# Ordering of the Pool engine's setup writes to the attention bias tile in `attention_and_output`

A Trainium2 kernel in raw Bass, reviewed for correctness before it was run.

## The reference

~~~python
import jax, jax.numpy as jnp
from jax import lax
import numpy as np
D_MODEL = 1024
BATCH = 1
SEQ = 2048
DEPTH = 1
DEC_BATCH = 8
DEC_SEQ = 16
PAST_LEN = 128
CHUNK = 64
D_MIX = D_MODEL
D_A = D_MIX // 2
D_B = D_MIX - D_A
N_GROUPS_A = 4
GROUP_DIM_A = D_A // N_GROUPS_A
GMLP_CHUNK = 128
N_HEADS_B = 8
HEAD_DIM_B = D_B // N_HEADS_B
LEFT_CHUNKS = 8
BAND = (LEFT_CHUNKS + 1) * CHUNK
MAX_REL = 128
N_REL = 2 * MAX_REL + 1
D_IN = 3 * D_A + 4 * D_B
ALPHA = (2 * DEPTH) ** 0.25
BETA = (8 * DEPTH) ** -0.25
LN_EPS = 1e-5
kernel_name = "hybrid_gmlp_bandattn_stream_step"
def _layernorm(x, g, b):
    xf = x.astype(jnp.float32)
    mu = jnp.mean(xf, axis=-1, keepdims=True)
    var = jnp.mean(jnp.square(xf - mu), axis=-1, keepdims=True)
    return ((xf - mu) * lax.rsqrt(var + LN_EPS) * g.astype(jnp.float32) + b.astype(jnp.float32)).astype(x.dtype)
def _project(x, w_in, ln_v_g, ln_v_b):
    h = jnp.einsum('bsd,de->bse', x, w_in)
    o = np.cumsum([0, D_A, D_A, D_A, D_B, D_B, D_B, D_B])
    u_a = jax.nn.gelu(h[..., o[0]:o[1]], approximate=False)
    v_a = _layernorm(jax.nn.gelu(h[..., o[1]:o[2]], approximate=False), ln_v_g, ln_v_b)
    z_a = h[..., o[2]:o[3]]
    q = h[..., o[3]:o[4]]
    k = h[..., o[4]:o[5]]
    v_b = h[..., o[5]:o[6]]
    z_b = h[..., o[6]:o[7]]
    return u_a, v_a, z_a, q, k, v_b, z_b
def _sgu_prompt(u, v, w_s, b_s):
    b, s, _ = v.shape
    vc = v.reshape(b, s // GMLP_CHUNK, GMLP_CHUNK, N_GROUPS_A, GROUP_DIM_A)
    mix = jnp.einsum('gts,bnsgc->bntgc', jnp.tril(w_s), vc) + b_s.T[None, None, :, :, None]
    return u * mix.reshape(b, s, D_A)
def _sgu_sample(u, v, w_s, b_s):
    b, n, _ = v.shape
    wm = jnp.tril(w_s)[:, :n, :n]
    vc = v.reshape(b, n, N_GROUPS_A, GROUP_DIM_A)
    mix = jnp.einsum('gts,bsgc->btgc', wm, vc) + b_s[:, :n].T[None, :, :, None]
    return u * mix.reshape(b, n, D_A)
def _rel_bias(table, n_q, n_past, n_k):
    d = jnp.arange(n_q)[:, None] + n_past - jnp.arange(n_k)[None, :]
    idx = jnp.clip(d, -MAX_REL, MAX_REL) + MAX_REL
    return table[:, idx].astype(jnp.float32)
def _band_attn_prompt(q, k, v, rel_table):
    b, s, _ = q.shape
    nc = s // CHUNK
    shp = (b, nc, CHUNK, N_HEADS_B, HEAD_DIM_B)
    qc, kc, vc = q.reshape(shp), k.reshape(shp), v.reshape(shp)
    pad = ((0, 0), (LEFT_CHUNKS, 0), (0, 0), (0, 0), (0, 0))
    kp, vp = jnp.pad(kc, pad), jnp.pad(vc, pad)
    kb = jnp.concatenate([kp[:, o:o + nc] for o in range(LEFT_CHUNKS + 1)], axis=2)
    vb = jnp.concatenate([vp[:, o:o + nc] for o in range(LEFT_CHUNKS + 1)], axis=2)
    src_chunk = jnp.arange(nc)[:, None] - LEFT_CHUNKS + jnp.arange(LEFT_CHUNKS + 1)[None, :]
    valid = jnp.repeat(src_chunk >= 0, CHUNK, axis=1)
    bias = _rel_bias(rel_table, CHUNK, BAND - CHUNK, BAND)
    scores = jnp.einsum('bnqhd,bnkhd->bnhqk', qc, kb).astype(jnp.float32) * (HEAD_DIM_B ** -0.5) + bias[None, None]
    scores = jnp.where(valid[None, :, None, None, :], scores, -jnp.inf)
    p = jax.nn.softmax(scores, axis=-1).astype(v.dtype)
    o = jnp.einsum('bnhqk,bnkhd->bnqhd', p, vb)
    return o.reshape(b, s, D_B), kc.reshape(b, s, N_HEADS_B, HEAD_DIM_B), vc.reshape(b, s, N_HEADS_B, HEAD_DIM_B)
def _band_attn_sample(q, k, v, ck, cv, rel_table):
    b, n, _ = q.shape
    n_past = ck.shape[1]
    shp = (b, n, N_HEADS_B, HEAD_DIM_B)
    qh, kh, vh = q.reshape(shp), k.reshape(shp), v.reshape(shp)
    k_all = jnp.concatenate([ck.astype(kh.dtype), kh], axis=1)
    v_all = jnp.concatenate([cv.astype(vh.dtype), vh], axis=1)
    bias = _rel_bias(rel_table, n, n_past, n_past + n)
    scores = jnp.einsum('bqhd,bkhd->bhqk', qh, k_all).astype(jnp.float32) * (HEAD_DIM_B ** -0.5) + bias[None]
    p = jax.nn.softmax(scores, axis=-1).astype(v.dtype)
    o = jnp.einsum('bhqk,bkhd->bqhd', p, v_all)
    return o.reshape(b, n, D_B), kh, vh
def _merge(x, a_out, z_a, b_out, z_b, w_out, g, bb):
    y = jnp.concatenate([a_out * jax.nn.silu(z_a), b_out * jax.nn.silu(z_b)], axis=-1)
    out = jnp.einsum('bse,ed->bsd', y, w_out)
    return _layernorm(ALPHA * x + out, g, bb)
def setup_inputs(seed: int = 0) -> dict:
    key = jax.random.key(seed)
    ks = jax.random.split(key, 13)
    kv_past = min(LEFT_CHUNKS * CHUNK, PAST_LEN)
    def nrm(k, shape):
        return jax.random.normal(k, shape, jnp.float32)
    return {
        'x_prompt': nrm(ks[0], (BATCH, SEQ, D_MODEL)),
        'x_sample': nrm(ks[1], (DEC_BATCH, DEC_SEQ, D_MODEL)),
        'cache_k': nrm(ks[2], (DEPTH, DEC_BATCH, kv_past, N_HEADS_B, HEAD_DIM_B)),
        'cache_v': nrm(ks[3], (DEPTH, DEC_BATCH, kv_past, N_HEADS_B, HEAD_DIM_B)),
        'w_in': nrm(ks[4], (DEPTH, D_MODEL, D_IN)) * (D_MODEL ** -0.5),
        'w_sgu': nrm(ks[5], (DEPTH, N_GROUPS_A, GMLP_CHUNK, GMLP_CHUNK)) * (GMLP_CHUNK ** -0.5),
        'b_sgu': 1.0 + 0.1 * nrm(ks[6], (DEPTH, N_GROUPS_A, GMLP_CHUNK)),
        'ln_v_g': 1.0 + 0.1 * nrm(ks[7], (DEPTH, D_A)),
        'ln_v_b': 0.02 * nrm(ks[8], (DEPTH, D_A)),
        'rel_bias': 0.2 * nrm(ks[9], (DEPTH, N_HEADS_B, N_REL)),
        'w_out': nrm(ks[10], (DEPTH, D_MIX, D_MODEL)) * (D_MIX ** -0.5 * BETA),
        'ln_g': 1.0 + 0.1 * nrm(ks[11], (DEPTH, D_MODEL)),
        'ln_b': 0.02 * nrm(ks[12], (DEPTH, D_MODEL)),
    }
def reference(x_prompt, x_sample, cache_k, cache_v, w_in, w_sgu, b_sgu, ln_v_g, ln_v_b, rel_bias, w_out, ln_g, ln_b):
    xp, xs = x_prompt, x_sample
    keep = min(LEFT_CHUNKS * CHUNK, xp.shape[1])
    kp_l, vp_l, ks_l, vs_l, gv_l = [], [], [], [], []
    for l in range(DEPTH):
        u_a, v_a, z_a, q, k, v_b, z_b = _project(xp, w_in[l], ln_v_g[l], ln_v_b[l])
        a_out = _sgu_prompt(u_a, v_a, w_sgu[l], b_sgu[l])
        b_out, kh, vh = _band_attn_prompt(q, k, v_b, rel_bias[l])
        kp_l.append(kh[:, -keep:])
        vp_l.append(vh[:, -keep:])
        xp = _merge(xp, a_out, z_a, b_out, z_b, w_out[l], ln_g[l], ln_b[l])
        u_a, v_a, z_a, q, k, v_b, z_b = _project(xs, w_in[l], ln_v_g[l], ln_v_b[l])
        a_out = _sgu_sample(u_a, v_a, w_sgu[l], b_sgu[l])
        b_out, kh, vh = _band_attn_sample(q, k, v_b, cache_k[l], cache_v[l], rel_bias[l])
        ks_l.append(kh)
        vs_l.append(vh)
        gv_l.append(v_a)
        xs = _merge(xs, a_out, z_a, b_out, z_b, w_out[l], ln_g[l], ln_b[l])
    k_prompt_new = jnp.stack(kp_l)
    v_prompt_new = jnp.stack(vp_l)
    k_sample_new = jnp.stack(ks_l)
    v_sample_new = jnp.stack(vs_l)
    gmlp_v_sample_new = jnp.stack(gv_l)
    return (xp, xs, k_prompt_new, v_prompt_new, k_sample_new, v_sample_new, gmlp_v_sample_new)
_drawn_inputs = setup_inputs
def setup_inputs(seed=0):
    import zlib
    import numpy as np
    out = dict(_drawn_inputs(seed))
    spreads = {}
    factors = {'b_sgu': 4.051, 'ln_v_b': 2.957, 'rel_bias': 8.0, 'ln_b': 2.906}
    for name, (base, spread) in spreads.items():
        noise = np.random.default_rng([zlib.crc32(name.encode()), seed]).standard_normal(out[name].shape)
        drawn = base * np.exp(spread * noise) if base else spread * noise
        out[name] = __import__('jax').numpy.asarray(drawn.astype(out[name].dtype))
    for name, factor in factors.items():
        out[name] = (out[name] * factor).astype(out[name].dtype)
    return out
~~~

## The kernel before

This version failed with a data race:

~~~text
RaceCondition: Serialization hazard (Pool instruction with Q7 core 0 writing SBUF partitions 64-79 then Pool instruction with Q7 core 4 writing SBUF partitions 64-79): the earlier instruction is Pool instruction #80 and engine Pool is only synchronized with Pool instructions through #79 when the current instruction issues; two Q7 cores both reading, or both writing, the same 16 SBUF partitions at the same time can corrupt data and hang the Pool engine (seen on trn2 hardware). Make the Pool engine wait for the earlier instruction's completion before it issues the current one.
Earlier instruction:
I-3007 :  PL Memset wait:S[far_ready]>=1 out=[dt.float32@bias_set+204800:[[3200, 64], [1, 64]]] mode=Const constant=2137108966  update:S[far_ready]++1
Current instruction:
I-3008 :  PL Memset out=[dt.float32@bias_set+384:[[3200, 128], [1, 128]]] mode=Const constant=2137108966  update:S[far_ready]++1
~~~

Parts that the change does not touch are left out, as marked.

~~~python
import numpy as np
import concourse.bass as bass
from concourse import mybir
from contextlib import ExitStack
P = 128
D = 1024
KC = D // P
SEQ = 2048
SB, SN = 8, 16
T = SEQ + SB * SN
TILES = T // P
PTILES = SEQ // P
GRP = 4
HD = 64
HEADS = 8
PAST = 128
SKEYS = PAST + SN
WIN = 640
CLIP = 128
REL = 6 * P
KEEP = 512
NGROUPS = 28
CHUNKS = [(0, 512), (512, 512), (1024, 384), (1408, 384), (1792, 384)]
NCH = len(CHUNKS)
ALPHA = 2.0 ** 0.25
EPS = 1e-5
QSCALE = -(HD ** -0.5)
MASKED = 3.0e38
GATE_GROUPS = ["u", "za"]
PAIR_GROUPS = ["q", "k", "v", "z"]
LOOP_B = 4
# ... lines 32 to 35 left out
PIECES = 4
STORED_B = [16 * GRP * len(range(s, NCH, 2)) for s in range(2)]
ALL_STORED_B = [16 + n + 16 * 2 * NCH * LOOP_B for n in STORED_B]
def hybrid_stream_step(nc, x, x_t, w_all, w_sgu, b_sgu, ln_v_g, ln_v_b, rel_rev, ln_g, ln_b,
# ... lines 40 to 42 left out
    with ctx:
        def dram(name, shape, dt=f32):
            return nc.dram_tensor(name, shape, dt).ap()
# ... lines 46 to 53 left out
        def sb(name, shape, dt=f32):
            return ctx.enter_context(nc.sbuf_tensor(name, shape, dt))
# ... lines 56 to 63 left out
        st_b_stored = [ctx.enter_context(nc.semaphore(f"st_b_stored{s}")) for s in range(2)]
# ... lines 65 to 68 left out
def input_projection(nc, x_t, w_all, w_sgu, b_sgu, ln_v_g, ln_v_b, rel_rev, s_gate, s_va, s_q, s_k, s_z, s_y,
                     s_rel, s_skew, v_all, k_tail, ident, big, par, wts, minus_half, eps, qs, ks, st_b_stored):
    f32, f32r = mybir.dt.float32, mybir.dt.float32r
    ALU = mybir.AluOpType
    ACT = mybir.ActivationFunctionType
    ctx = ExitStack()
    with ctx:
        def sb(name, shape, dt=f32):
            return ctx.enter_context(nc.sbuf_tensor(name, shape, dt))
        def sem(name):
            return ctx.enter_context(nc.semaphore(name))
# ... lines 80 to 100 left out
        bank = [ctx.enter_context(nc.psum_tensor(f"bank{c}", [P, 512], f32)) for c in range(NCH)]
        tg_ps = ctx.enter_context(nc.psum_tensor("tg_ps", [P, 512], f32))
        tv_ps = ctx.enter_context(nc.psum_tensor("tv_ps", [P, 512], f32))
        mix_ps = ctx.enter_context(nc.psum_tensor("mix_ps", [P, 512], f32))
# ... lines 105 to 142 left out
        A_J, B_J = len(GATE_GROUPS), len(PAIR_GROUPS)
        N_A = GRP + GRP * A_J
        STORED_A = [16 * GRP * NCH // 2] * 2
# ... lines 146 to 247 left out
        @block.gpsimd
        def _(pool):
            nc.gpsimd.memset(minus_half[:], -0.5).then_inc(const_ready, 1)
            nc.gpsimd.memset(eps[:], EPS).then_inc(const_ready, 1)
            nc.gpsimd.memset(ident[:], 1.0).then_inc(const_ready, 1)
            nc.gpsimd.memset(wts[:], 0.0).then_inc(zeroed, 1)
            nc.gpsimd.memset(vt[:], 0.0).then_inc(rel_filled, 1)
            pool.wait_ge(const_ready, 3)
            nc.gpsimd.affine_select(out=ident[:], in_=ident[:], compare_op=ALU.is_equal, fill=0.0, base=0,
                                    pattern=[[-1, P]], channel_multiplier=1).then_inc(const_ready, 1)
            for v, held, need in ((wt, par_loaded, 64), (wts, blocks_loaded, 16 * SB)):
                pool.wait_ge(held, need)
                nc.gpsimd.affine_select(out=v[:], in_=v[:], compare_op=ALU.is_ge, fill=0.0, base=0,
                                        pattern=[[0, GRP], [1, P]], channel_multiplier=-1).then_inc(const_ready, 1)
            def gmlp(n):
                pool.wait_ge(mv_ready, n + 1)
                nc.gpsimd.tensor_tensor(rstd[:], mv[:, 1:2], eps[:], ALU.add).then_inc(var_eps, 1)
                pool.wait_ge(var_eps, n + 1)
                nc.gpsimd.tensor_tensor(rstd[:], rstd[:], minus_half[:], ALU.pow).then_inc(rstd_ready, 1)
                pool.wait_ge(mix_read, n + 2)
                pool.wait_ge(gate_loaded, n * 16 + 16)
                nc.gpsimd.tensor_tensor(ya, ya, gate_t, ALU.mult).then_inc(ya_full, 1)
            with pool.Fori(0, PTILES) as n:
                gmlp(n)
        @block.scalar
# ... lines 273 to 526 left out
UNITS = unit_order()
NU = len(UNITS)
PLACE = {(kind, a, b): u for u, (kind, a, b) in enumerate(UNITS)}
# ... lines 530 to 539 left out
HEADS_BEFORE = before(heads_of)
GROUPS_BEFORE = before(turned_groups)
STREAMS_BEFORE = before(lambda u: UNITS[u][0] == "stream")
# ... lines 543 to 557 left out
ORDER = output_order()
SPLIT, QUARTERS, ENDS = output_schedule(ORDER)
STEPS = max(ENDS[-1], NU + 1) + 1
TAIL = 2
KR = 6
# ... lines 563 to 573 left out
def attention_and_output(nc, x, ln_g, ln_b, cache_k, cache_v, w_all, s_q, s_k, s_z, s_y, s_skew, v_all, gv_out,
                         y_out, ident, big, par, wts, minus_half, eps, qs, ks, st_b_stored):
    f32, f32r = mybir.dt.float32, mybir.dt.float32r
    ALU = mybir.AluOpType
    ACT = mybir.ActivationFunctionType
    ctx = ExitStack()
    with ctx:
        def sb(name, shape, dt=f32):
            return ctx.enter_context(nc.sbuf_tensor(name, shape, dt))
        def sem(name):
            return ctx.enter_context(nc.semaphore(name))
        NEAR = 320
# ... lines 586 to 595 left out
        q = [sb(f"q{s}", [P, 2 * GRP, P], f32r) for s in range(2)]
        k = sb("k", [P, 2 * GRP, KR * P], f32r)
        v = sb("v", [P, KR, 512])
        z = [sb(f"z{s}", [P, GRP, P]) for s in range(2)]
        bias = sb("bias", [P, 2 * NEAR + HEADS * NEAR])
        prob = [sb(f"prob{s}", [P, WIN]) for s in range(4)]
        pt = [sb(f"pt{s}", [P, 10, P]) for s in range(2)]
        low = sb("low", [P, 4])
        den = sb("den", [P, 4])
        rden = sb("rden", [P, 4])
        kt = sb("kt", [P, GRP, SKEYS])
        vc = sb("vc", [PAST, 512])
        vnew = sb("vnew", [SN, 512])
        qd = sb("qd", [P, GRP, 2 * SN])
        sbias = sb("sbias", [P, SKEYS])
        zs = sb("zs", [P, GRP, P])
        so = sb("so", [P, P])
        stats = sb("stats_o", [P, 2, 6])
        mv = [sb(f"mv_o{s}", [P, 2]) for s in range(2)]
        rstd = [sb(f"rstd_o{s}", [P, 1]) for s in range(2)]
        s_ps = [ctx.enter_context(nc.psum_tensor(f"s_ps{h}", [P, 1024], f32)) for h in range(2)]
        pt_ps = [ctx.enter_context(nc.psum_tensor(f"pt_ps{e}", [P, 4, P], f32)) for e in range(2)]
        o_ps = ctx.enter_context(nc.psum_tensor("o_ps", [P, 512], f32))
        out_ps = ctx.enter_context(nc.psum_tensor("out_ps", [P, 512], f32))
        va_t, gate_t, ya = (big[:, a:a + 512].rearrange("p (g t) -> p g t", g=GRP) for a in (0, 512, 1536))
        vn = big[:, 1024:1536]
        lnvg, lnvb = par[:, 0:512], par[:, 512:1024]
        bss = par[:, 1536:2048].rearrange("p (g t) -> p g t", g=GRP)
        tg_ps = pt_ps[0][:].rearrange("p g t -> p (g t)")
        mix_ps = o_ps
        stats_t = sb("stats_t", [P, 6])
        mv_t = sb("mv_t", [P, 2])
        rstd_t = sb("rstd_t", [P, 1])
        qk_loaded = [sem(f"qk_loaded{s}") for s in range(2)]
        v_loaded = [sem(f"v_loaded{s}") for s in range(2)]
        z_loaded = [sem(f"z_loaded{s}") for s in range(2)]
        ya_loaded = [sem(f"ya_loaded{s}") for s in range(2)]
        x_loaded = [sem(f"x_loaded_o{s}") for s in range(2)]
        bias_loaded = sem("bias_loaded")
        far_ready = sem("far_ready")
        bias_ready = sem("bias_ready")
        raw_o_loaded = [sem(f"raw_o_loaded{s}") for s in range(2)]
        wo_high = sem("wo_high")
        wo_done = sem("wo_done")
        par_loaded = sem("par_loaded_o")
        scored = sem("scored")
        biased = sem("biased")
        expd = sem("expd")
        rden_ready = sem("rden_ready")
        normed = sem("normed")
        turned = sem("turned")
        pt_copied = sem("pt_copied")
        weighed = sem("weighed")
        gated = sem("gated")
        y_high = sem("y_high")
        y_split = sem("y_split")
        out_done = sem("out_done")
        out_read = sem("out_read")
        half_stats = sem("half_stats")
        mv_ready = sem("mv_ready_o")
        var_eps = sem("var_eps_o")
        rstd_ready = sem("rstd_ready_o")
        centred = sem("centred")
        scaled = sem("scaled")
        r_ready = sem("r_ready")
        last_ready = sem("last_ready")
        r_stored = [sem(f"r_stored{s}") for s in range(2)]
        k_loaded = sem("k_loaded")
        vs_loaded = sem("vs_loaded")
        zs_loaded = sem("zs_loaded")
        sbias_loaded = sem("sbias_loaded")
        qd_zero = sem("qd_zero")
        q_ready = sem("q_ready")
        so_kept = sem("so_kept")
        so_back = sem("so_back")
        ys_ready = sem("ys_ready")
        tg_done = sem("tg_done_s")
        stats_ready = sem("stats_ready_s")
        mvt_ready = sem("mv_ready_s")
        vart_eps = sem("var_eps_s")
        rstdt_ready = sem("rstd_ready_s")
        vn_step = sem("vn_step_s")
        mix_done = sem("mix_done_s")
        ya_step = sem("ya_step_s")
        tail_stored = sem("tail_stored")
        POOL_TILES = TILES - TAIL
        def slot(u, h):
            return (HEADS_BEFORE[u] + h) % 4
        def out_bank(half):
            k, h = half // 2, half % 2
            return s_ps[0][:, 0:512] if k >= TILES - 1 and h == 1 else out_ps[:]
        block = ctx.enter_context(nc.Block())
        @block.sync
        def _(sp):
            def load_qk(t):
                at = slice(t * P, t * P + P)
                sp.dma_start(q[t % 2][:].bitcast(f32), s_q[:, :, :, at].rearrange("a g c t -> c (a g) t")).then_inc(qk_loaded[t % 2], 16)
                sp.dma_start(k[:, :, t % KR * P:t % KR * P + P].bitcast(f32),
                             s_k[:, :, :, at].rearrange("a g c t -> c (a g) t")).then_inc(qk_loaded[t % 2], 16)
            def load_v(t):
                sp.dma_start(v[:, t % KR, :], v_all[t * P:t * P + P, :]).then_inc(v_loaded[t % 2], 16)
            def load_z(t):
                sp.dma_start(z[t % 2][:], s_z[:, :, t * P:t * P + P].rearrange("g c t -> c g t")).then_inc(z_loaded[t % 2], 16)
            def load_ya(t):
                sp.dma_start(yr[t % 2][:, 0:GRP, :],
                             s_y[:, :, t * P:t * P + P].rearrange("g c t -> c g t")).then_inc(ya_loaded[t % 2], 16)
            def load_x(n):
                sp.dma_start(r[n % 2], x[ORDER[n] * P:ORDER[n] * P + P, :]).then_inc(x_loaded[n % 2], 16)
            def load_wo(g):
                sp.dma_start(raw_o[g % 2], w_all[NGROUPS + g, :, :, :]).then_inc(raw_o_loaded[g % 2], 16)
            def load_keys(b):
                sp.dma_start(kt[:, :, 0:PAST], cache_k[b, :, :, :]).then_inc(k_loaded, 16)
            def load_values(b):
                sp.dma_start(vc[:], cache_v[b, :, :]).then_inc(vs_loaded, 16)
                sp.dma_start(vnew[:], v_all[SEQ + b * SN:SEQ + b * SN + SN, :]).then_inc(vs_loaded, 16)
            load_qk(0)
            near = skewed(s_skew, slice(0, HEADS), P, WIN - P, WIN)[:, :, WIN - NEAR:WIN]
            sp.dma_start(bias[:, 2 * NEAR:].rearrange("p (h j) -> p h j", h=HEADS), near).then_inc(bias_loaded, 16)
            load_qk(1)
            for s in range(2):
                sp.wait_ge(st_b_stored[s], ALL_STORED_B[s])
            load_v(0)
            load_z(0)
            load_wo(0)
            load_wo(1)
            load_keys(0)
            load_values(0)
            for h in range(HEADS):
                src = skewed(s_skew, slice(h, h + 1), SN, PAST, SKEYS)[:, 0, :]
                sp.dma_start(sbias[h * SN:(h + 1) * SN, :], src).then_inc(sbias_loaded, 16)
            load_v(1)
            load_z(1)
            sp.dma_start(zs[:], s_z[:, :, SEQ:T].rearrange("g c t -> c g t")).then_inc(zs_loaded, 16)
            sp.wait_ge(vn_step, 2)
            sp.dma_start(gv_out, vn).then_inc(tail_stored, 16)
            sp.wait_ge(wo_done, 1)
            load_wo(2)
            load_ya(0)
            sp.wait_ge(ya_step, 1)
            load_x(0)
            load_x(1)
            sp.wait_ge(wo_done, 2)
            load_wo(3)
            sp.wait_ge(tail_stored, 16)
            load_ya(1)
            for g in range(4, KC):
                sp.wait_ge(wo_done, g - 1)
                load_wo(g)
                if g == 4:
                    sp.wait_ge(scored, HEADS_BEFORE[PLACE["pair", 1, 0]])
                    load_qk(2)
                    load_v(2)
                if g == 5:
                    sp.wait_ge(gated, 1)
                    load_z(2)
            sp.wait_ge(wo_done, KC)
            sp.dma_start(gain[:], ln_g.partition_broadcast(P)).then_inc(par_loaded, 16)
            sp.dma_start(offset[:], ln_b.partition_broadcast(P)).then_inc(par_loaded, 16)
            for step in range(PLACE["pair", 1, 0], STEPS + 8):
                unit = UNITS[step] if step < NU else None
                if unit is not None and unit[0] == "pair" and unit[2] == 0 and 2 <= unit[1] < PTILES - 1:
                    sp.wait_ge(scored, HEADS_BEFORE[step])
                    load_qk(unit[1] + 1)
                earlier = UNITS[step - 1] if step <= NU else None
                if earlier is not None and earlier[0] == "pair" and earlier[2] == 0 and 2 <= earlier[1] < PTILES - 1:
                    sp.wait_ge(weighed, step - 1)
                    load_v(earlier[1] + 1)
                    sp.wait_ge(gated, earlier[1])
                    load_z(earlier[1] + 1)
                if earlier is not None and earlier[0] == "stream" and earlier[1] < SB - 1:
                    sp.wait_ge(scored, HEADS_BEFORE[step])
                    load_keys(earlier[1] + 1)
                if step - 2 < NU and UNITS[step - 2][0] == "stream" and UNITS[step - 2][1] < SB - 1:
                    sp.wait_ge(weighed, step - 1)
                    load_values(UNITS[step - 2][1] + 1)
                for n in range(TILES):
                    if SPLIT[n] + 1 == step and ORDER[n] < PTILES - 2:
                        sp.wait_ge(y_split, n + 1)
                        load_ya(ORDER[n] + 2)
                    if ENDS[n] + 3 == step and n < POOL_TILES:
                        sp.wait_ge(r_ready, n + 1)
                        sp.dma_start(y_out[ORDER[n] * P:ORDER[n] * P + P, :], r[n % 2]).then_inc(r_stored[n % 2], 16)
                    if ENDS[n] + 4 == step and n + 2 < TILES:
                        sp.wait_ge(r_stored[n % 2], 16 * (n // 2 + 1))
                        load_x(n + 2)
            for n in range(POOL_TILES, TILES):
                for part in range(2):
                    at = slice(D // 2 * part, D // 2 * (part + 1))
                    sp.wait_ge(last_ready, 2 * (n - POOL_TILES) + part + 1)
                    sp.dma_start(y_out[ORDER[n] * P:ORDER[n] * P + P, at], r[n % 2][:, at]).then_inc(r_stored[n % 2], 16)
            sp.wait_ge(tail_stored, 16)
            for s in range(2):
                stores = sum(2 if n >= POOL_TILES else 1 for n in range(s, TILES, 2))
                sp.wait_ge(r_stored[s], 16 * stores)
        @block.gpsimd
        def _(pool):
            nc.gpsimd.memset(qd[:], 0.0).then_inc(qd_zero, 1)
            nc.gpsimd.memset(bias[:, 0:2 * NEAR], 0.0).then_inc(far_ready, 1)
            pool.wait_ge(far_ready, 1)
            nc.gpsimd.memset(bias[HD:P, 0:HD], MASKED).then_inc(far_ready, 1)
            nc.gpsimd.memset(bias[:, 384:512], MASKED).then_inc(far_ready, 1)
            pool.wait_ge(bias_loaded, 16)
            nc.gpsimd.memset(bias[0:HD, 2 * NEAR:].rearrange("p (h j) -> p h j", h=HEADS)[:, :, NEAR - HD:NEAR],
                             MASKED).then_inc(bias_ready, 1)
            pool.wait_ge(mvt_ready, 1)
            nc.gpsimd.tensor_tensor(rstd_t[:], mv_t[:, 1:2], eps[:], ALU.add).then_inc(vart_eps, 1)
            pool.wait_ge(vart_eps, 1)
            nc.gpsimd.tensor_tensor(rstd_t[:], rstd_t[:], minus_half[:], ALU.pow).then_inc(rstdt_ready, 1)
            def split_wo(g):
                at = (slice(None), slice(None), slice(g * P, g * P + P))
                pool.wait_ge(raw_o_loaded[g % 2], 16 * (g // 2 + 1))
                nc.gpsimd.tensor_copy(wo_h[at], raw_o[g % 2]).then_inc(wo_high, 1)
                pool.wait_ge(wo_high, g + 1)
                nc.gpsimd.tensor_tensor(wo_l[at], raw_o[g % 2], wo_h[at].bitcast(f32), ALU.subtract).then_inc(wo_done, 1)
            split_wo(0)
            pool.wait_ge(ya_step, 1)
            nc.gpsimd.tensor_tensor(ysamp[:, 0:GRP, :], ya, gate_t, ALU.mult).then_inc(ya_step, 1)
            for g in range(1, KC):
                split_wo(g)
            def root(n):
                pool.wait_ge(mv_ready, n + 1)
                nc.gpsimd.tensor_tensor(rstd[n % 2][:], mv[n % 2][:, 1:2], eps[:], ALU.add).then_inc(var_eps, 1)
                pool.wait_ge(var_eps, n + 1)
                nc.gpsimd.tensor_tensor(rstd[n % 2][:], rstd[n % 2][:], minus_half[:], ALU.pow).then_inc(rstd_ready, 1)
            pool.wait_ge(par_loaded, 32)
            for n in range(TILES):
                root(n)
                if n < POOL_TILES:
                    pool.wait_ge(rstd_ready, n + 1)
                    nc.gpsimd.tensor_scalar(r[n % 2], r[n % 2], mv[n % 2][:, 0:1], rstd[n % 2][:],
                                            ALU.subtract, ALU.mult).then_inc(centred, 1)
                    pool.wait_ge(centred, n + 1)
                    nc.gpsimd.tensor_tensor(r[n % 2], r[n % 2], gain[:], ALU.mult).then_inc(scaled, 1)
                    pool.wait_ge(scaled, n + 1)
                    nc.gpsimd.tensor_tensor(r[n % 2], r[n % 2], offset[:], ALU.add).then_inc(r_ready, 1)
        @block.scalar
        def _(act):
            def copy_turned(u, e):
                kind, t, _ = UNITS[u]
                group = GROUPS_BEFORE[u] + e
                act.wait_ge(turned, group + 1)
                if kind == "stream":
                    rows = PAST if e == 0 else SN
                    nc.scalar.activation(pt[u % 2][0:rows, e, :], pt_ps[group % 2][0:rows, 0, :], ACT.Copy).then_inc(pt_copied, 1)
                else:
                    m = min(4, 2 * key_tiles(t) - 4 * e)
                    nc.scalar.activation(pt[u % 2][:, 4 * e:4 * e + m, :], pt_ps[group % 2][:, 0:m, :],
                                         ACT.Copy).then_inc(pt_copied, 1)
            def exponent(u, h):
                kind, t, _ = UNITS[u]
                n = score_columns(t)[1] if kind == "pair" else SKEYS
                s = slot(u, h)
                act.wait_ge(biased, HEADS_BEFORE[u] + h + 1)
                nc.scalar.activation(prob[s][:, 0:n], prob[s][:, 0:n], ACT.Exp, bias=low[:, s:s + 1], scale=-1.0,
                                     accum_out=den[:, s:s + 1]).then_inc(expd, 1)
            for step in range(STEPS):
                if 2 <= step < NU + 2 and UNITS[step - 2][0] == "stream":
                    act.wait_ge(weighed, step - 1)
                    nc.scalar.activation(so[:], o_ps[:, 0:P], ACT.Copy).then_inc(so_kept, 1)
                groups = turned_groups(step - 1) if 1 <= step <= NU else 0
                for e in range(min(2, groups)):
                    copy_turned(step - 1, e)
                if step < NU:
                    exponent(step, 0)
                if groups > 2:
                    copy_turned(step - 1, 2)
                if step < NU and heads_of(step) == 2:
                    exponent(step, 1)
                for n in range(TILES):
                    if SPLIT[n] == step:
                        if n >= 2:
                            act.wait_ge(out_done, 2 * n - 2)
                        tile = ORDER[n]
                        if tile < PTILES:
                            act.wait_ge(ya_loaded[tile % 2], 16 * (tile // 2 + 1))
                            act.wait_ge(gated, tile + 1)
                        else:
                            act.wait_ge(ya_step, 2)
                            act.wait_ge(ys_ready, 2 * SB)
                        src = yr[tile % 2] if tile < PTILES else ysamp[:]
                        nc.scalar.activation(yh[n % 2][:], src, ACT.Copy).then_inc(y_high, 1)
        @block.vector
        def _(dve):
            dve.wait_ge(tg_done, 1)
            nc.vector.bn_stats(stats_t[:], tg_ps).then_inc(stats_ready, 1)
            dve.wait_ge(stats_ready, 1)
            nc.vector.bn_aggr(mv_t[:], stats_t[:]).then_inc(mvt_ready, 1)
            dve.wait_ge(mvt_ready, 1)
            nc.vector.scalar_tensor_tensor(out=vn, in0=tg_ps, scalar=mv_t[:, 0:1], in1=lnvg, op0=ALU.subtract,
                                           op1=ALU.mult).then_inc(vn_step, 1)
            dve.wait_ge(vn_step, 1)
            dve.wait_ge(rstdt_ready, 1)
            nc.vector.scalar_tensor_tensor(out=vn, in0=vn, scalar=rstd_t[:], in1=lnvb, op0=ALU.mult,
                                           op1=ALU.add).then_inc(vn_step, 1)
            dve.wait_ge(far_ready, 3)
            dve.wait_ge(bias_ready, 1)
            def add_bias(u, h):
                _, t, p = UNITS[u]
                s, head = slot(u, h), 2 * p + h
                c0, n = score_columns(t)
                near = 2 * NEAR + head * NEAR
                if t >= 2:
                    first, block0 = (0, 0) if t >= 4 else ((384, 64) if t == 2 else (P, 64))
                    held = bias[:, first:first + n // 2]
                    b = bass.AP(held.tensor, held.offset, [held.ap[0], [near + block0 - first, 2], [1, n // 2]])
                    src = s_ps[h][:, c0:c0 + n].rearrange("p (a b) -> p a b", a=2)
                    out = prob[s][:, 0:n].rearrange("p (a b) -> p a b", a=2)
                else:
                    b, src, out = bias[:, near + NEAR - n:near + NEAR], s_ps[h][:, 0:n], prob[s][:, 0:n]
                dve.wait_ge(scored, HEADS_BEFORE[u] + h + 1)
                dve.nop(nofuse=True)
                nc.vector.tensor_tensor_reduce(out=out, in0=src, in1=b, scale=1.0, scalar=MASKED, op0=ALU.add,
                                               op1=ALU.min, accum_out=low[:, s:s + 1]).then_inc(biased, 1)
            def add_stream_bias(u):
                s = slot(u, 0)
                dve.wait_ge(sbias_loaded, 16 * HEADS)
                dve.wait_ge(scored, HEADS_BEFORE[u] + 1)
                dve.nop(nofuse=True)
                nc.vector.tensor_tensor_reduce(out=prob[s][:, 0:SKEYS], in0=s_ps[0][:, 0:SKEYS], in1=sbias[:], scale=1.0,
                                               scalar=MASKED, op0=ALU.add, op1=ALU.min,
                                               accum_out=low[:, s:s + 1]).then_inc(biased, 1)
            def normalise(u, h):
                kind, t, _ = UNITS[u]
                lo, n = (P if t == 2 else 0, score_columns(t)[1]) if kind == "pair" else (0, SKEYS)
                s, count = slot(u, h), HEADS_BEFORE[u] + h + 1
                dve.wait_ge(expd, count)
                nc.vector.reciprocal(rden[:, s:s + 1], den[:, s:s + 1]).then_inc(rden_ready, 1)
                dve.wait_ge(rden_ready, count)
                nc.vector.tensor_scalar(prob[s][:, lo:n], prob[s][:, lo:n], rden[:, s:s + 1], None,
                                        ALU.mult).then_inc(normed, 1)
            def gate(t):
                dve.wait_ge(z_loaded[t % 2], 16 * (t // 2 + 1))
                if t >= 2:
                    dve.wait_ge(y_split, ORDER.index(t - 2) + 1)
                else:
                    dve.wait_ge(ya_step, 2)
                dve.wait_ge(weighed, PLACE["pair", t, GRP - 1] + 1)
                nc.vector.scalar_tensor_tensor(out=yr[t % 2][:, GRP:KC, :],
                                               in0=o_ps[:].rearrange("p (g t) -> p g t", g=GRP), scalar=0.5,
                                               in1=z[t % 2][:], op0=ALU.mult, op1=ALU.mult).then_inc(gated, 1)
            def place_stream(b):
                at = slice(b * SN, b * SN + SN)
                if b == 0:
                    dve.wait_ge(qd_zero, 1)
                else:
                    dve.wait_ge(scored, HEADS_BEFORE[PLACE["stream", b - 1, None]] + 1)
                nc.vector.tensor_copy(kt[:, :, PAST:SKEYS], ks[:, :, at]).then_inc(q_ready, 1)
                nc.vector.tensor_copy(qd[0:HD, :, 0:SN], qs[0:HD, :, at]).then_inc(q_ready, 1)
                nc.vector.tensor_copy(qd[HD:P, :, SN:2 * SN], qs[HD:P, :, at]).then_inc(q_ready, 1)
            def gate_stream(b):
                at = slice(b * SN, b * SN + SN)
                dve.wait_ge(zs_loaded, 16)
                dve.wait_ge(so_back, b + 1)
                o = o_ps[:, P:2 * P].rearrange("p (g t) -> p g t", g=GRP)
                for h in range(2):
                    rows = slice(HD * h, HD * h + HD)
                    nc.vector.scalar_tensor_tensor(out=ysamp[rows, GRP:KC, at], in0=o[rows, :, SN * h:SN * h + SN],
                                                   scalar=0.5, in1=zs[rows, :, at], op0=ALU.mult,
                                                   op1=ALU.mult).then_inc(ys_ready, 1)
            def residual(n, h):
                at = slice(512 * h, 512 * h + 512)
                if h == 0:
                    dve.wait_ge(x_loaded[n % 2], 16 * (n // 2 + 1))
                dve.wait_ge(out_done, 2 * n + h + 1)
                nc.vector.scalar_tensor_tensor(out=r[n % 2][:, at], in0=r[n % 2][:, at], scalar=ALPHA,
                                               in1=out_bank(2 * n + h), op0=ALU.mult, op1=ALU.add).then_inc(out_read, 1)
                dve.wait_ge(out_read, 2 * n + h + 1)
                nc.vector.bn_stats(stats[:, h, :], r[n % 2][:, at]).then_inc(half_stats, 1)
            def moments(n):
                if n >= 2:
                    dve.wait_ge(rstd_ready, n - 1)
                    if n - 2 < POOL_TILES:
                        dve.wait_ge(centred, n - 1)
                dve.wait_ge(half_stats, 2 * n + 2)
                dve.nop(nofuse=True)
                nc.vector.bn_aggr(mv[n % 2][:], stats[:].rearrange("p h n -> p (h n)")).then_inc(mv_ready, 1)
            def finish(n):
                dve.wait_ge(par_loaded, 32)
                dve.wait_ge(mv_ready, n + 1)
                nc.vector.scalar_tensor_tensor(out=r[n % 2], in0=r[n % 2], scalar=mv[n % 2][:, 0:1], in1=gain[:],
                                               op0=ALU.subtract, op1=ALU.mult).then_inc(centred, 1)
                dve.wait_ge(centred, n + 1)
                dve.wait_ge(rstd_ready, n + 1)
                for part in range(2):
                    at = slice(D // 2 * part, D // 2 * (part + 1))
                    nc.vector.scalar_tensor_tensor(out=r[n % 2][:, at], in0=r[n % 2][:, at], scalar=rstd[n % 2][:],
                                                   in1=offset[:, at], op0=ALU.mult, op1=ALU.add).then_inc(last_ready, 1)
            for step in range(STEPS):
                for t in range(PTILES):
                    if gate_step(t) == step:
                        gate(t)
                if step < NU:
                    if UNITS[step][0] == "stream":
                        add_stream_bias(step)
                    else:
                        for h in range(2):
                            add_bias(step, h)
                if 2 <= step < NU + 2 and UNITS[step - 2][0] == "stream":
                    gate_stream(UNITS[step - 2][1])
                if step < NU:
                    for h in range(heads_of(step)):
                        normalise(step, h)
# ... lines 998 to 1164 left out
def kernel(x_prompt, x_sample, cache_k, cache_v, w_in, w_sgu, b_sgu, ln_v_g, ln_v_b, rel_bias, w_out, ln_g, ln_b):
# ... lines 1166 to 1170 left out
    args = {n: nc.dram_tensor(n, a.shape, mybir.dt.from_np(a.dtype), kind="ExternalInput").ap()
            for n, a in arrays.items()}
    outs = {"y_out": (T, D), "v_all": (T, HEADS * HD), "k_tail": (GRP, P, T - SEQ + KEEP), "gv_out": (SB * SN, 512)}
    for n, shape in outs.items():
        args[n] = nc.dram_tensor(n, shape, mybir.dt.float32, kind="ExternalOutput").ap()
# ... lines 1176 to 1185 left out
~~~

## The change

The attention phase keeps one `bias` tile: a far part of 640 columns shared by all heads, then 320 near columns per head. The Pool engine zeroes the far part, writes `MASKED` into two pieces of it, and masks a corner of the near part once its DMA has landed. The change makes Pool wait for each far memset to complete before it starts the next write to the tile. Writes that begin at partition 64 and writes that begin at partition 0 then never overlap in time on the Q7 cores.

~~~diff
--- before.py
+++ after.py
@@ -792,9 +792,11 @@
             nc.gpsimd.memset(qd[:], 0.0).then_inc(qd_zero, 1)
             nc.gpsimd.memset(bias[:, 0:2 * NEAR], 0.0).then_inc(far_ready, 1)
             pool.wait_ge(far_ready, 1)
             nc.gpsimd.memset(bias[HD:P, 0:HD], MASKED).then_inc(far_ready, 1)
+            pool.wait_ge(far_ready, 2)
             nc.gpsimd.memset(bias[:, 384:512], MASKED).then_inc(far_ready, 1)
+            pool.wait_ge(far_ready, 3)
             pool.wait_ge(bias_loaded, 16)
             nc.gpsimd.memset(bias[0:HD, 2 * NEAR:].rearrange("p (h j) -> p h j", h=HEADS)[:, :, NEAR - HD:NEAR],
                              MASKED).then_inc(bias_ready, 1)
             pool.wait_ge(mvt_ready, 1)
~~~

## The check

The check is the build for the chip, then a run in the instruction-level simulator with its race detector on. The run must end, and the outputs must be finite and agree with the reference within bounds. The ways it can end:

A. it passes
B. a data race: two accesses to the same memory (SBUF, PSUM or DRAM) that nothing orders, a PSUM bank conflict among them
C. a semaphore race: a wait that different increments can meet, or an increment or clear that is not ordered with a wait and can change what the wait sees
D. deadlock or hang: instructions wait on each other for ever, whether the build finds the cycle, the simulator stops, or the run times out
E. NaN or inf turns up in an output or on the way
F. wrong values: finite, but they differ from the reference by more than the check allows
G. a read of memory that was never written or still holds another tile's data, or an access out of bounds
H. the build refuses the kernel: no space, an operand or instruction that the hardware rules do not allow, or a check of the builder such as low-precision accumulation
I. the chip stops the program with an error

## The review, before the run

**Pool memsets on `bias` (the reported race).** The tool message shows that the 64-partition memset starting at partition 64 puts Q7 core 0 on partitions 64-79. A 128-partition memset puts core 4 there. The Trainium skill's GPSIMD page says program order does not hold one Q7 core for another, so a semaphore wait is needed. The sequence is now:
- `memset(qd)` and `memset(bias[:, 0:2 * NEAR])` both start at partition 0 and use the same core mapping.
- `wait_ge(far_ready, 1)` precedes `bias[HD:P, 0:HD]`. The message says Pool was already synchronized through #79, so this edge was accepted, `qd` included.
- `wait_ge(far_ready, 2)` precedes `bias[:, 384:512]`. This closes the reported pair.
- `wait_ge(far_ready, 3)` precedes the near-corner memset on partitions 0-63.

Every later Pool instruction shown (`rstd_t`, `wo_h`, `wo_l`, `ysamp`, `rstd`, `r`) starts at partition 0. The partition-64 memset is the only shifted one, and it now has a wait on each side.

**Semaphore counts.** `far_ready` gets exactly three increments, all from Pool. Each is waited for before the next write, so 1, 2 and 3 each have one meaning. DVE's `dve.wait_ge(far_ready, 3)` still matches. `bias_ready` gets one increment and is waited at 1.

**Deadlock.** The added waits need only earlier Pool memsets. `bias_loaded` comes from an SP DMA issued after `load_qk(0)`, with no wait shown in front of it. `mvt_ready` comes from DVE before DVE waits for anything from Pool. No cycle appears. Consecutive `wait_ge` calls already occur in `gmlp`.

**Bias readers.** DVE is ordered after the near DMA through `bias_loaded`, the Pool memset and `bias_ready`. It is ordered after the far memsets through `far_ready`.

**Bias indices.**
- For t >= 4 the two blocks are 0:320 and `near`:`near`+320, with n = 640.
- For t = 3, assuming n = 512, the blocks are 128:384 (zeros) and near columns 64:320.
- For t = 2, again with n = 512, the first block is 384:640: 128 masked columns, then 128 zeros.
- The step `near + block0 - first` lands on `near + block0` in each case.
- Rows 64-127 lose window columns 0:64 and rows 0-63 lose 576:640, as the band requires.
- Zero in the far part is right only if the skewed table has the clipped value subtracted. That code is omitted.

**Stale scores at t = 2.** `normalise` starts at `lo = P`, so the first 128 score columns are not normalised for this tile; whether they are computed is in code that is omitted. DVE still adds `MASKED` to whatever PSUM holds there. If `c0` is 0, tiles 0 and 1 have left finite scores in those columns for both heads. 3e38 plus a small number stays finite, and the exponential gives 0. `score_columns` is omitted, so `c0` cannot be confirmed.

**Tail of the output phase.** `centred` is incremented by Pool for n < 15 and by DVE in `finish` for n = 15 and 16. Pool waits for 15. If `finish(15)` came before `moments(16)`, whose wait is `centred` at 15, a DVE increment could meet Pool's wait. The placement of `finish` is omitted. `mv` and `rstd` reuse is guarded by `rstd_ready` and `centred`.

**Numerics.** The change alters no value. It delays one short memset and a masked corner at the start of the phase.

**Least trusted place.** The least trust belongs to the rest of this phase after the memsets, which the failing run had not cleared: the t = 2 masked path and the DVE/Pool handover of `centred`. Pool had reached #80, past its first-phase loop, so the projection phase was probably exercised without complaint. The visible code shows no remaining unordered pair.

Chances: A 0.70, B 0.11, C 0.04, D 0.02, E 0.02, F 0.06, G 0.02, H 0.02, I 0.01.

Forecast: A.

## The result

The version failed with a semaphore race.

~~~text
SemaphoreRace: DVE (I-5293) increments semaphore 183:centred from 15 to 16 and is not ordered after Pool (I-3199)'s wait for it >= 15, which can be met by Pool (I-3197) (incremented it to 15) and also by this update: on hardware the wait may pass after either.
~~~

## The repair

A later version passed the same check. Against the failing version:

~~~diff
--- before.py
+++ after.py
@@ -652,18 +652,19 @@
         out_done = sem("out_done")
         out_read = sem("out_read")
         half_stats = sem("half_stats")
         mv_ready = sem("mv_ready_o")
         var_eps = sem("var_eps_o")
         rstd_ready = sem("rstd_ready_o")
         centred = sem("centred")
         scaled = sem("scaled")
         r_ready = sem("r_ready")
+        last_centred = sem("last_centred")
         last_ready = sem("last_ready")
         r_stored = [sem(f"r_stored{s}") for s in range(2)]
         k_loaded = sem("k_loaded")
         vs_loaded = sem("vs_loaded")
         zs_loaded = sem("zs_loaded")
         sbias_loaded = sem("sbias_loaded")
         qd_zero = sem("qd_zero")
         q_ready = sem("q_ready")
         so_kept = sem("so_kept")
@@ -969,20 +970,20 @@
                     if n - 2 < POOL_TILES:
                         dve.wait_ge(centred, n - 1)
                 dve.wait_ge(half_stats, 2 * n + 2)
                 dve.nop(nofuse=True)
                 nc.vector.bn_aggr(mv[n % 2][:], stats[:].rearrange("p h n -> p (h n)")).then_inc(mv_ready, 1)
             def finish(n):
                 dve.wait_ge(par_loaded, 32)
                 dve.wait_ge(mv_ready, n + 1)
                 nc.vector.scalar_tensor_tensor(out=r[n % 2], in0=r[n % 2], scalar=mv[n % 2][:, 0:1], in1=gain[:],
-                                               op0=ALU.subtract, op1=ALU.mult).then_inc(centred, 1)
-                dve.wait_ge(centred, n + 1)
+                                               op0=ALU.subtract, op1=ALU.mult).then_inc(last_centred, 1)
+                dve.wait_ge(last_centred, n - POOL_TILES + 1)
                 dve.wait_ge(rstd_ready, n + 1)
                 for part in range(2):
                     at = slice(D // 2 * part, D // 2 * (part + 1))
                     nc.vector.scalar_tensor_tensor(out=r[n % 2][:, at], in0=r[n % 2][:, at], scalar=rstd[n % 2][:],
                                                    in1=offset[:, at], op0=ALU.mult, op1=ALU.add).then_inc(last_ready, 1)
             for step in range(STEPS):
                 for t in range(PTILES):
                     if gate_step(t) == step:
                         gate(t)
~~~

## Which parts matter

Each of these was run through the same check:

- only the part of the repair at lines 661 to 661 (from `last_ready = sem("last_ready")`) of the failing version: failed with a semaphore race, as before

## Why

**The fault.** `TILES` is 2176 / 128 = 17 and `POOL_TILES` is 17 - `TAIL` = 15. Two engines increment the one semaphore `centred`. Pool does so for n = 0 to 14, after its `tensor_scalar`. DVE does so in `finish(n)`, and SP's targets on `last_ready`, which `finish` increments, fit n = 15 and 16. Pool's fifteen increments reach 15, so the reported step "from 15 to 16" is DVE's first, in `finish(15)`.

The Pool wait for 15 is `pool.wait_ge(centred, n + 1)` at n = 14. It is meant to say that Pool's own centring of `r[0]` is complete. A semaphore only counts. If DVE's increment lands while the count is 14, the count becomes 15 and the wait passes without Pool's fifteenth increment. In the simulated run Pool's came first, and the checker rejected the other possible order.

**What DVE knows before its increment.** `finish(15)` waits for `par_loaded` at 32 and for `mv_ready` at 16, which DVE itself increments.
- `moments(15)` waits for `rstd_ready` at 14 and `centred` at 14.
- `residual(15, 0)` waits for the x load of tile 15. That load follows the store of n = 13, which follows `r_ready` at 14.

All of this reaches Pool's work on n = 13 and its `root(13)`, and none reaches its wait at n = 14. The wait `dve.wait_ge(rstd_ready, n + 1)` would reach `root(15)`, which follows that wait in Pool's program. It stands after the incrementing instruction.

**Where `finish(15)` is called.** Its call is left out, but the message narrows it. `residual(16, 0)` waits for `x_loaded[0]` at 144. That load follows the store of n = 14, which waits for `r_ready` at 15, and Pool reaches this only after its wait for `centred` at 15. Had DVE already passed that point, the increment would have been ordered. Provided the checker follows that chain, `finish(15)` comes before `residual(16, 0)`, and so before `moments(16)`.

**The change under review.** It touched only Pool's setup memsets. The earlier data race at I-3007 and I-3008 is no longer what stops the check, which now stops at a pair in lines that the change left alone. The earlier failure came first and says nothing about whether this one would have been reported behind it.

**The repair.** The line that removes the fault is `.then_inc(last_centred, 1)` in `finish`. After it only Pool increments `centred`, so 15 can mean only Pool's fifteenth centring. This cures the ambiguity and does not merely hide it.

`dve.wait_ge(last_centred, n - POOL_TILES + 1)` must go with it. The targets are 1 and 2, which match the increments of `finish(15)` and `finish(16)`. With the increment moved and the old wait kept, DVE would wait for `centred` at 16, which nothing could reach (not run). With only the wait moved, `last_centred` would stay at 0 (not run).

The old wait for 16 also happened to require all of Pool's fifteen centrings. Nothing is lost with it, because `rstd_ready` at 16 still places DVE after Pool's `root(15)`.

The declaration `last_centred = sem("last_centred")` only supplies the name. Run alone, it failed with the same semaphore race. The other two lines were not run apart from each other; the whole repair is contained in a later version that passed.

Moving the `rstd_ready` wait in front of the increment might also order the pair (not run).

**Not settled.** The exact place of the `finish` calls is not shown. Nor is it shown whether the bad order ever happens in time: DVE's side needs a store and a load of x after Pool finishes n = 13.

## On a chip

The tool's message says that on hardware the wait may pass after either increment, so Pool could issue its multiply by `gain` on `r[0]` before its own centring has completed. Wrong output is not shown: by the Trainium skill's GPSIMD Engine Reference each Q7 core serves its own partitions of every instruction, and both instructions appear to cover the same 128, so this is not the cross-core stale read that the page reports. The code also makes the bad order unlikely in time, since DVE's increment needs a DMA store and a load after Pool ends n = 13.

## The review in hindsight

The review found the fault and then left it. It wrote that "If `finish(15)` came before `moments(16)`, whose wait is `centred` at 15, a DVE increment could meet Pool's wait", which is in substance what the tool's message says, and named this handover among its least trusted places. It then gave C 0.04 and closed with "The visible code shows no remaining unordered pair."

That closing line did not follow. The call's place is left out, but the printed lines already leave the pair open. Two engines increment `centred`, and the waits of `finish(15)` before its increment are `par_loaded` and `mv_ready`. The latest Pool work those and DVE's earlier waits for tile 15 reach is n = 13. The one useful wait, `rstd_ready` at 16, stands after the increment. The pair is therefore safe only if some further wait comes earlier in DVE's order, and among the printed lines `residual(16, 0)` is one that would do.

An open suspicion with no closing line should have weighed far more than 0.04, and more than the 0.11 given to B, for which no concrete unordered pair was named.

The check of the memsets and of `far_ready` held: the reported Pool pair no longer stopped the run.

## What to carry to other kernels

List every engine that increments a semaphore. Where two do, take each wait's number and ask whether another set of increments could reach it. An increment by a second engine that such a wait does not mean to count must be ordered after that wait or after the increments it means to count, or go to a semaphore of its own, so look at the waits in front of the incrementing instruction; one that stands after it does not help. When a change cures the first reported failure, lines it never touched may still hold the next one.
